# A change to a kernel

A Trainium2 kernel in raw Bass. Each change is traced through the code before it is run; then its result is given, and at the end why.

## The inputs

From the reference program:

~~~python
D_MODEL = 2048
BATCH = 1
SEQ = 256
DEPTH = 2
N_MIXERS = 2
N_POOL_LAYERS = (DEPTH + 1) // 2
N_ATTN_LAYERS = DEPTH // 2
EPS = 1e-6
POOL_WINDOWS = (2, 4, 8, 16)
N_POOL_GROUPS = 4
POOL_GROUP_DIM = D_MODEL // N_POOL_GROUPS
POOL_IN = 2 * D_MODEL
N_HEADS = 16
HEAD_DIM = D_MODEL // N_HEADS
ATTN_WIDTH = N_HEADS * HEAD_DIM
ROT_DIM = HEAD_DIM // 4
IDX_HEADS = 16
IDX_DIM = 64
IDX_ROT = IDX_DIM // 4
ROPE_THETA = 500000.0
TOP_K_MAX = 256
Q_BLOCK = 128
ATTN_SPLITS = (ATTN_WIDTH, 2 * ATTN_WIDTH, 3 * ATTN_WIDTH, 4 * ATTN_WIDTH,
               4 * ATTN_WIDTH + IDX_HEADS * IDX_DIM,
               4 * ATTN_WIDTH + IDX_HEADS * IDX_DIM + IDX_DIM)
ATTN_IN = 4 * ATTN_WIDTH + IDX_HEADS * IDX_DIM + IDX_DIM + IDX_HEADS
DEPTH_2 = 1
M_HEADS = 4
M_HEAD_DIM = 256
M_WIDTH = M_HEADS * M_HEAD_DIM
M_CHUNK = 128
CONV_WIDTH = 4
A_HEADS = 8
A_HEAD_DIM = 128
A_WIDTH = A_HEADS * A_HEAD_DIM
MOBA_BLOCK = 256
MOBA_TOPK = 3
ROPE_THETA_2 = 10000.0
D_FF = 4 * D_MODEL
def setup_inputs(seed=0):
    out = dict(first_inputs(seed))
    for name, value in second_inputs(seed + 1).items():
        if name != "x":
            out[name + "_2"] = value
    return out
def setup_inputs(seed=0):
    import zlib
    import numpy as np
    out = dict(_drawn_inputs(seed))
    spreads = {}
    factors = {'norm_g': 4.995, 'conv_b_2': 8.0, 'i_bias_2': 64.0}
    for name, (base, spread) in spreads.items():
        noise = np.random.default_rng([zlib.crc32(name.encode()), seed]).standard_normal(out[name].shape)
        drawn = base * np.exp(spread * noise) if base else spread * noise
        out[name] = __import__('jax').numpy.asarray(drawn.astype(out[name].dtype))
    for name, factor in factors.items():
        out[name] = (out[name] * factor).astype(out[name].dtype)
    return out
~~~

## The kernel

This version passes the check below. Parts that the changes do not touch are left out, as marked.

~~~python
from contextlib import ExitStack, contextmanager
import concourse.bass as bass
import numpy as np
from concourse import mybir
F32 = mybir.dt.float32
F32R = mybir.dt.float32r
I32 = mybir.dt.int32
ALU = mybir.AluOpType
ACT = mybir.ActivationFunctionType
P = 128
S = 256
NT = S // P
D = 2048
KC = D // P
NBLK = 512
KPC = 2
CPB = KC // KPC
RAW = 8
SPL = 4
AHEAD = 3
EPS = 1e-6
HD = 128
# ... lines 23 to 34 left out
C_ID, C_TRI, C_CUM, C_ONE, C_FRQ = 0, 128, 512, 640, 768
FRQ1, FRQI, FRQ2 = 16, 8, 64
C_ALL = C_FRQ + FRQ1 + FRQI + FRQ2
# ... lines 38 to 51 left out
RIDE = {u: 2 * KC + 2 * KC * (u - 2) for u in RIDERS.values()}
JOBS, SPLITS = {}, {}
def _jobs():
    n = s = 0
    for name, jobs, split in (
        ("norm0", 4, True), ("pool_v", 4, True), ("group", 4, True), ("norm1", 4, True), ("idx_q", 2, False),
# ... lines 58 to 74 left out
class Chain:
    def __init__(self, eng, sem):
        self.eng, self.sem, self.n, self.off = eng, sem, 0, 0
    def __call__(self, ins):
        ins.then_inc(self.sem, 1)
# ... lines 80 to 89 left out
def build(nc, x, c, positions, norm_g, mod_w, mod_b, pool_w_in, pool_w_grp, pool_scale, pool_w_out, attn_w_in,
# ... lines 91 to 93 left out
    with ExitStack() as ctx:
# ... lines 95 to 101 left out
        xa_hi, xa_lo = sb("xa_hi", [P, KC, S], F32R), sb("xa_lo", [P, KC, S], F32R)
        xb_hi, xb_lo = sb("xb_hi", [P, KC, S], F32R), sb("xb_lo", [P, KC, S], F32R)
        XA, XB = (xa_hi, xa_lo), (xb_hi, xb_lo)
        T = sb("T", [P, 4, 2 * D])
# ... lines 106 to 112 left out
        vec3 = sb("vec3", [P, 2 * KC])
# ... lines 114 to 116 left out
        csil = sb("csil", [P, KC])
        scl = sb("scl", [P, 2, KC])
        idx_w = sb("idx_w", [P, NT, IDX_HEADS])
        ifb = sb("ifb", [P, 8])
        small = sb("small", [P, 12, 8])
# ... lines 122 to 130 left out
        ps = ctx.enter_context(nc.psum_tensor("ps", [P, 8, 512], F32))
        ident, tri, cum = con[:, C_ID:C_ID + P], con[:, C_TRI:C_TRI + CAUS], con[:, C_CUM:C_CUM + P]
        ones, freqs = con[:, C_ONE:C_ONE + P], con[:, C_FRQ:C_ALL]
        def tok(i, cols=D, at=0):
            return T[:, i, at:at + NT * cols].rearrange("p (t n) -> p t n", t=NT)
        def feat(i, n=KC):
# ... lines 137 to 142 left out
        mod_acc = [sum_first[:, 0], sum_first[:, 1], wide[:], T[:, 0, 0:D], T[:, 0, D:2 * D], wide[:]]
# ... lines 144 to 158 left out
        gate_i, gate_u, gate_f, gate_w, cum_f, m_max, m_nmax, m_floor, m_e = (
            small[:, i, :].rearrange("p (t h) -> p t h", t=NT) for i in range(9))
        r_mix, r_ffn, r_out = (small[:, 11, 2 * i:2 * i + 2] for i in range(3))
        C_, G0, G1, PSC, MIXP, FFNP, CVB, MLN = (vec1[:, 16 * i:16 * i + 16] for i in range(8))
# ... lines 163 to 169 left out
        dve_step, act_step = sem("dve_step"), sem("act_step")
# ... lines 171 to 176 left out
        mod_sum, sum_taken, row_ready, row_stored = sem("mod_sum"), sem("sum_taken"), sem("row_ready"), sem("row_stored")
# ... lines 178 to 182 left out
        scl_ready, picked, qi_ready = sem("scl_ready"), sem("picked"), sem("qi_ready")
# ... lines 184 to 215 left out
        block = ctx.enter_context(nc.Block())
        @block.sync
        def _(sp):
            def load(src, b, j, B, first=False, cols=NBLK):
                if not first:
                    sp.wait_ge(lo_ready, B * CPB + (j + 1 - RAW))
                sp.dma_start(raw[:, j, :, 0:cols], src(b, j)).then_inc(landed[j], 16)
            def load_phase(name, cols=NBLK):
                B0, _, n = PHASES[name]
                src, u = SOURCES[name], RIDERS.get(name)
                for j in range(CPB):
# ... lines 227 to 236 stand in the diff
                            load(src, b, j, b + B0, cols=cols)
                            if u:
                                ride(u, b, j)
            sp.dma_start(con[:], consts).then_inc(in_landed, 16)
            for v, row, n, src in (
                (0, 0, 16, c[0]), (0, 16, 16, norm_g[0]), (0, 32, 16, norm_g[1]), (0, 48, 16, pool_scale[0]),
                (0, 64, 16, norm_mix_pre_2[0]), (0, 80, 16, norm_ffn_pre_2[0]), (0, 96, 16, conv_b_2[0]),
                (0, 112, 8, mlstm_norm_2[0]), (1, 0, 16, conv_w_2[0, 0]), (1, 16, 16, conv_w_2[0, 1]),
                (1, 32, 16, conv_w_2[0, 2]), (1, 48, 16, conv_w_2[0, 3]),
            ):
                sp.dma_start(stage[row:row + n, v, 0:P], src.rearrange("(r n) -> r n", n=P)).then_inc(vec_landed, 16)
            with nc.allow_non_contiguous_dma(reason="a position to a partition"):
                for i, pos in enumerate((positions, positions_2)):
                    sp.dma_start(posi[:, i, :], pos[0].rearrange("(t p) -> p t", p=P)).then_inc(in_landed, 16)
            for i, bias in enumerate((i_bias_2, f_bias_2)):
                sp.dma_start(ifb[:, 4 * i:4 * i + 4], bias[0:1, :].to_broadcast([P, 4])).then_inc(in_landed, 16)
            sp.dma_start(T0[:], x[0].rearrange("(t p) n -> p t n", p=P)).then_inc(x_landed, 16)
            mws = [mod_w[i].rearrange("(k p) (u n) -> p u k n", p=P, n=D) for i in range(2)]
            for u in range(2):
                for k in range(KC):
                    if u or k >= 4:
                        sp.wait_ge(mod_used, u * KC + k - 3)
                    sp.dma_start(mod_raw[:, k % 4, :], mws[0][:, u, k, :]).then_inc(mod_landed[k % 4], 16)
            def ride(u, b, j, first=False):
                if not first:
                    sp.wait_ge(mod_used, b * CPB + (RIDE[u] + j - 3))
                sp.dma_start(ride_raw[:, j % 4:j % 4 + 1, :],
                             mws[u // 3][:, u % 3, bass.ds(b * 4 + j // 2, 1), j % 2 * 1024:j % 2 * 1024 + 1024]
                             ).then_inc(ride_landed[j % 4], 16)
# ... lines 266 to 288 left out
            with sp.Fori(0, 3) as i:
# ... lines 290 to 294 left out
            for i in range(2 * NT):
                t, c0 = i % 2, i // 2 * (D // 2)
                sp.wait_ge(out_done, i + 1)
                sp.dma_start(out[0, t * P:(t + 1) * P, c0:c0 + D // 2], T3[:, t, c0:c0 + D // 2]
                             ).then_inc(out_stored, 16)
            sp.wait_ge(out_stored, 16 * 2 * NT)
        @block.gpsimd
        def _(pool):
# ... lines 303 to 306 left out
            def clear(u):
                nc.gpsimd.memset(mod_acc[u], 0.0).then_inc(acc_zero, 1)
# ... lines 309 to 311 left out
                pool.dma_start(mod_acc[u][0:1, :], mod_b[u // 3:u // 3 + 1, u % 3 * D:u % 3 * D + D]
# ... lines 313 to 315 left out
            pool.wait_ge(mod_used, 2 * KC)
            pool.dma_start(amat[:], windows).then_inc(amat_landed, 16)
            pool.wait_ge(tp_ready, JOBS["norm0"] + 4)
# ... lines 319 to 345 left out
        def _(act):
            step = Chain(act, act_step)
            def hi(B, o, cols=NBLK):
                lap = B + o // CPB
                act.wait_ge(landed[o % RAW], lap * 16 + 16)
                if not (isinstance(B, int) and B == 0 and o < SPL):
                    act.wait_ge(w_used, lap * CPB + (o % CPB + 1 - SPL))
                nc.scalar.copy(w_hi[:, o % SPL, :, 0:cols], raw[:, o % RAW, :, 0:cols]).then_inc(hi_ready, 1)
            def evac(dst, A, done, func=ACT.Copy, scale=None):
                act.wait_ge(w_used, done)
                if scale is not None:
                    for t in range(NT):
                        ins = nc.scalar.activation(dst[:, t, :], ps[:, bass.ds((A % 2) * 2 + t, 1), :]
                                                   .rearrange("p a n -> p (a n)"), func, scale=scale[:, t:t + 1])
                    ins.then_inc(acc_free, 1)
# ... lines 361 to 371 left out
            def blk(B, hooks=None, last=False, cols=NBLK):
                if hooks and AHEAD - 1 in hooks:
                    hooks[AHEAD - 1]()
                for o in range(AHEAD, CPB if last else CPB + AHEAD):
                    hi(B, o, cols if o < CPB else NBLK)
# ... lines 377 to 388 left out
            def root(i, n):
                act.wait_ge(ms_ready, i + 1)
                nc.scalar.activation(rs[:, 0:n], t8[:, 0:n], ACT.Sqrt).then_inc(root_ready, 1)
            def square(k, src, dst, junk):
                nc.scalar.activation(junk, src, ACT.Square, accum_out=dst).then_inc(sq_part, 1)
                act.wait_ge(sq_part, k + 1)
            def squares(k, b, junk, *srcs):
                for i, src in enumerate(srcs):
                    for t in range(NT):
                        square(k + (i * NT + t), src[:, t, :], ms_part[:, i, t, bass.ds(b, 1)], junk)
            def quarter(src, b):
                return src[:, :, bass.ds(b * NBLK, NBLK)]
            junk_a, junk_b = (X[1][:, 0:2, :].rearrange("p f t -> p (f t)") for X in (XA, XB))
            def feed(name, X, scale=None, shift=None):
                def group(g):
                    buf = (tmp[:], stage_f)[g % 2]
# ... lines 405 to 412 stand in the diff
                        for f in range(4):
                            ins = nc.scalar.activation(
                                buf[:, f, :], ps[:, p0 + f // 2, f % 2 * S:f % 2 * S + S], ACT.Identity,
                                bias=shift[:, 4 * g + f:4 * g + f + 1], scale=scale[:, 4 * g + f:4 * g + f + 1])
                        ins.then_inc(tp_evac, 1)
# ... lines 418 to 425 stand in the diff
            nc.scalar.activation(rot[:], rot[:], ACT.Sin).then_inc(rot_ready, 1)
            act.wait_ge(x_landed, 16)
# ... lines 428 to 435 stand in the diff
                evac(stage[:], A, B * CPB + CPB)
            pool_job = splits("pool_v", XB)
# ... lines 438 to 444 stand in the diff
            for o in range(AHEAD, CPB + AHEAD):
                hi(B0, o)
                if o in (4, 6, 8, 10):
                    g = (o - 4) // 2
                    act.wait_ge(tp_ready, jg + g)
                    evac(stage[:], A0 + g, B0 * CPB + 2 * g + 2)
                if o in (7, 9):
                    split(jg + (o - 7) // 2, sg + (o - 7) // 2, XA, (o - 7) // 2, tmp[:])
            def to_residual(name, job):
                def each(b, B, A):
                    act.wait_ge(tp_ready, job)
                    if COMBINED[name] or not isinstance(b, int):
# ... lines 457 to 462 stand in the diff
            phase("pool_out", to_residual("pool_out", JOBS["group"] + 4), pool_squares, at=4,
                  first={2: lambda: split(jg + 2, sg + 2, XA, 2, tmp[:]), 6: lambda: split(jg + 3, sg + 3, XA, 3, tmp[:])})
            pool_squares(3)
            root(1, NT)
            def to_stage(name, norm=None, scale=None):
                def each(b, B, A):
                    act.wait_ge(tp_ready, b + JOBS[name])
                    if norm:
                        act.wait_ge(x_ready, SPLITS[norm] + 4)
                    evac(stage[:], A, B * CPB + CPB, scale=scale)
                return each
            phase("idx_q", to_stage("idx_q", "norm1"), first=feed("norm1", XB, scl[:, 1, :], vec3[:, 16:32]))
            narrow("idx_kw", 80, JOBS["idx_kw"])
            def index_relu(b):
                act.wait_ge(staged, b + STAGED["qk"])
                for i in range(2):
                    act.wait_ge(sc_ready, b * 2 + (i + 1))
                    nc.scalar.activation(probs[:, i, :], ps[:, 6 + i, 0:CAUS], ACT.Relu).then_inc(relu_ready, 1)
            to_qk = to_stage("qk")
            B0, A0, n = PHASES["qk"]
            with act.Fori(0, n) as b:
                blk(b + B0, {8: lambda: index_relu(b)})
# ... lines 485 to 491 stand in the diff
            phase("gate", lambda b, B, A: evac(T3[:, :, bass.ds(b * NBLK, NBLK)], A, B * CPB + CPB, ACT.Silu))
            act.wait_ge(picked, 1)
            def copy_probs(h, i):
                act.wait_ge(pt_ready, h + 1)
                if i >= 2 or h >= DSA_HEADS:
                    act.wait_ge(pv_ready, h - 1)
                nc.scalar.copy(probs_t[:, i % 2, :], ps[:, 6 + i % 2, 0:CAUS]).then_inc(pt_copied, 1)
            def attention(h0, e0, heads, name, g0):
                for i in range(heads + 3):
                    if i < heads:
                        act.wait_ge(masked, h0 + i + 1)
                        for t, (a, z) in enumerate(((0, P), (P, CAUS))):
                            last = nc.scalar.activation(
                                probs[:, i % 2, a:z], probs[:, i % 2, a:z], ACT.Exp, bias=nmx[:, i % 2, t:t + 1],
                                scale=HD ** -0.5, accum_out=den[:, i % 4, t:t + 1])
# ... lines 507 to 530 left out
            phase("m_qk", to_stage("m_qk", scale=r_mix), conv_silu, at=9,
# ... lines 532 to 540 left out
            def decays():
# ... lines 542 to 545 left out
                nc.scalar.activation(m_floor, m_floor, ACT.Exp, scale=-1.0).then_inc(g_act, 1)
            B0, A0, n = PHASES["m_v"]
            act.wait_ge(res_done, 1)
            for b, hooks in enumerate(({3: forget_exp, 4: forget_log}, {9: decays})):
                blk(B0 + b, hooks)
                evac(m_v[:, :, b * NBLK:(b + 1) * NBLK], A0 + b, (B0 + b) * CPB + CPB, scale=r_mix)
# ... lines 552 to 563 left out
            phase("a_qk", to_stage("a_qk", scale=r_mix), first={4: mlstm_split(0), 6: mlstm_split(1)})
            phase("a_v", lambda b, B, A: evac(a_v[:, :, bass.ds(b * NBLK, NBLK)], A, B * CPB + CPB, scale=r_mix))
# ... lines 566 to 570 left out
            B0, A0, n = PHASES["branch"]
            def branch(b, first=False):
                B, A = b + B0, b * 2 + A0
                for o in range(AHEAD, CPB + AHEAD):
                    hi(B, o)
                    if o == 6:
                        if not first:
                            split(b + (JOBS["branch"] - 1), b + (SPLITS["branch"] - 1), XB, b - 1, tmp[:])
                        act.wait_ge(tp_ready, b + JOBS["branch"])
                        evac(stage[:], A, B * CPB + 4)
                act.wait_ge(x_ready, b + SPLITS["branch"])
                evac(tmp_t, A + 1, B * CPB + 8)
# ... lines 583 to 588 stand in the diff
                squares(b * NT + SQ["mix_out"], b, junk_a, quarter(T2, b))
            phase("mix_out", mix_out,
                  first={6: lambda: split(JOBS["branch"] + 3, SPLITS["branch"] + 3, XB, 3, tmp[:])})
            root(5, NT)
            for i in range(2 * NT):
                act.wait_ge(sum_ready, i + 1)
                t, c0 = i % 2, i // 2 * (D // 2)
                square(SQ["norm3"] + i, T3[:, t, c0:c0 + D // 2], ms_part[:, 1, t, i // 2:i // 2 + 1],
                       xa_lo[:, 0:4, :].rearrange("p f t -> p (f t)"))
            J, X0, C0 = JOBS["ffn"], SPLITS["ffn"], COMBINED["ffn"]
            def up(e, half, B, A, after=None):
                for h in range(2):
# ... lines 601 to 623 left out
                        split(e * 2 + (J + 3), e * 2 + (X0 + 3), XB, 2 * (1 - half) + 1, tmp[:])
                    take(0)
                blk(B, {6: mid, 10: lambda: take(1)})
                blk(B + 1, {6: lambda: take(2), 10: lambda: take(3)}, last=last)
                if last:
                    take(3)
            up(0, 0, FB, FA, after="norm")
            up(1, 1, FB + 2, FA + 2, after="up")
            dn(0, 0, FB + 4, FA + 4)
            with act.Fori(0, 3) as i:
                up(i * 2 + 2, 0, i * 8 + (FB + 6), i * 12 + (FA + 8))
# ... lines 635 to 640 stand in the diff
        @block.vector
        def _(dve):
            step = Chain(dve, dve_step)
            tt, ts, stt = nc.vector.tensor_tensor, nc.vector.tensor_scalar, nc.vector.scalar_tensor_tensor
            def lo(B, o, cols=NBLK):
                dve.wait_ge(hi_ready, (B + o // CPB) * CPB + (o % CPB + 1))
                part = slice(0, cols)
                tt(w_lo[:, o % SPL, :, part], raw[:, o % RAW, :, part], w_hi[:, o % SPL, :, part].bitcast(F32),
                   ALU.subtract).then_inc(lo_ready, 1)
            def blk(B, hooks=None, last=False, cols=NBLK, ride=None, b=None, ride_to=CPB + AHEAD):
                if hooks and AHEAD - 1 in hooks:
                    hooks[AHEAD - 1]()
                for o in range(AHEAD, CPB if last else CPB + AHEAD):
                    lo(B, o, cols if o < CPB else NBLK)
                    if ride and o < ride_to:
                        rider(ride, b, o)
                    if hooks and o in hooks:
                        hooks[o]()
            def phase(name, each=None, out=None, low=None, per=0, first=None):
                B0, A0, n = PHASES[name]
                u = RIDERS.get(name)
                if u and name != "pool_v":
                    for o in range(AHEAD):
                        rider(u, 0, o)
                blk(B0, first, ride=u, b=0)
                if each:
                    each(0, A0)
                if n > 1:
                    def hooks(b):
                        return {5: lambda: out(b - 1), 6: lambda: low(b - 1)} if out else None
                    with step.loop(1, n - 1 if u else n, per) as b:
                        blk(b + B0, hooks(b), ride=u, b=b)
                        if each:
                            each(b, b + A0)
                    if u:
                        blk(n - 1 + B0, hooks(n - 1), ride=u, b=n - 1, ride_to=CPB)
                        if each:
                            each(n - 1, n - 1 + A0)
            def leave(n, dst, scale=None, shift=None, bank=None):
                dve.wait_ge(tp_ready, n + 1)
                p0 = job_bank(n) if bank is None else bank
                src = ps[:, p0:p0 + 2, :].rearrange("p b (f t) -> p (b f) t", t=S)
                if scale is None:
                    nc.vector.tensor_copy(dst, src).then_inc(tp_evac, 1)
                elif shift is None:
                    tt(dst, src, scale.unsqueeze(2).to_broadcast([P, 4, S]), ALU.mult).then_inc(tp_evac, 1)
                else:
                    step(tt(dst, src, scale.unsqueeze(2).to_broadcast([P, 4, S]), ALU.mult))
                    tt(dst, dst, shift.unsqueeze(2).to_broadcast([P, 4, S]), ALU.add).then_inc(tp_evac, 1)
# ... lines 690 to 694 left out
            def outs(name, X, scale=None):
                def out(b):
                    leave(b + JOBS[name], tmp[:], None if scale is None else scale[:, bass.ds(b * 4, 4)])
                return out, lambda b: low_part(b + SPLITS[name], X, b, tmp[:])
            def newton(i, y, m, n):
                q = small[:, 9, 0:n]
# ... lines 701 to 704 left out
                step(ts(q, q, -0.5, 1.5, ALU.mult, ALU.add))
                step(tt(y, y, q, ALU.mult))
            def rstd(i, n, width, squares):
                dve.wait_ge(sq_part, squares)
                ts(t8[:, 0:n], ms[:, 0:n], 1.0 / width, EPS, ALU.mult, ALU.add).then_inc(ms_ready, 1)
                newton(i, rs[:, 0:n], t8[:, 0:n], n)
            def sum_parts(dst, k, n=4):
                part = ms_part[:, k]
                if n == 4:
                    step(tt(part[:, :, 0:2], part[:, :, 0:2], part[:, :, 2:4], ALU.add))
                step(tt(dst, part[:, :, 0], part[:, :, 1], ALU.add))
# ... lines 716 to 719 left out
            def feed(name, X, scale=None):
                bufs = (tmp[:], stage_f)
                def out(g):
                    if scale is not None:
                        leave(JOBS[name] + g, bufs[g % 2], scale[:, 4 * g:4 * g + 4])
# ... lines 725 to 735 left out
            def rotate(src, heads, half, at):
# ... lines 737 to 748 left out
                step(tt(x2, x2, tb, ALU.add))
# ... lines 750 to 758 left out
            for dst, turn in ((cos, 0.25), (sin, 0.0)):
                step(ts(turns, ang, 1.0 / (2 * np.pi), turn, ALU.mult, ALU.add))
                step(ts(turns, turns, MAGIC, None, ALU.add))
                step(ts(turns, turns, MAGIC, None, ALU.subtract))
                step(stt(dst, turns, -TWO_PI[0], ang, ALU.mult, ALU.add))
                for part in TWO_PI[1:]:
                    step(stt(dst, turns, -part, dst, ALU.mult, ALU.add))
                step(ts(dst, dst, 2 * np.pi * turn, PI_CLAMP, ALU.add, ALU.min))
# ... lines 767 to 773 left out
            for u in range(2):
                dve.wait_ge(bias_landed, 16 * u + 16)
                for k in range(KC):
                    dve.wait_ge(mod_landed[k % 4], 16 * (4 * u + k // 4 + 1))
                    stt(mod_acc[u], mod_raw[:, k % 4, :], csil[:, k:k + 1], mod_acc[u], ALU.mult, ALU.add
                        ).then_inc(mod_used, 1)
                    dve.wait_ge(mod_used, u * KC + k + 1)
                if u == 0:
                    rstd(0, NT, D, NT)
                    to_diag(rs)
            def rider(u, b, o):
                if o == 0 and isinstance(b, int):
                    dve.wait_ge(bias_landed, 16 * u + 16)
                c0 = b * CPB + (o % CPB + o // CPB * CPB)
                at = o % 2 * 1024
                lap = b * 2 + (2 * KC // 16 * 4 * (u - 2) + o // 4 + 1)
                dve.wait_ge(ride_landed[o % 4], lap * 16)
                acc = mod_acc[u][:, at:at + 1024]
# ... lines 792 to 810 stand in the diff
            phase("pool_v", None, out, low, first={**hooks, 2: first_riders})
            phase("pool_gate", first={5: lambda: out(3), 6: lambda: low(3)})
            B0, A0, _ = PHASES["group"]
            gout, glow = outs("group", XA, PSC)
            for o in range(AHEAD, CPB + AHEAD):
                lo(B0, o)
                if o in (4, 6, 8, 10):
                    g = (o - 4) // 2
                    dve.wait_ge(acc_free, A0 + g + 1)
                    tt(stage[:], stage[:], T1[:, :, NBLK * g:NBLK * g + NBLK], ALU.mult).then_inc(staged, 1)
                if o in (7, 9):
                    gout((o - 7) // 2)
# ... lines 823 to 827 left out
            def add_residual(name, k, dst):
                def each(b, A):
# ... lines 830 to 837 left out
                    ins = tt(dst[:, :, cols], dst[:, :, cols], stage[:], ALU.add)
                    if k == 1:
                        ins.then_inc(combined, 1)
                    else:
                        step(ins)
                        tt(stage[:], T0[:, :, cols], final_w[:, cols].unsqueeze(1).to_broadcast([P, NT, NBLK]),
                           ALU.mult).then_inc(staged, 1)
                return each
            phase("pool_out", add_residual("pool_out", 1, T2), per=1,
                  first={2: group_rest, 5: lambda: gout(3), 6: lambda: glow(3)})
            dve.wait_ge(sq_part, SQ["norm1"] + 8)
# ... lines 849 to 855 stand in the diff
                dve.sem_inc(staged, 1)
            def qi_out(b):
                leave(b + JOBS["idx_q"], qi_t[:, bass.ds(b * 4, 4), :])
            phase("idx_q", index_q, qi_out, lambda b: None, per=7, first=feed("norm1", XB))
            blk(PHASES["idx_kw"][0], {5: lambda: qi_out(1)}, cols=80)
            def kw_out():
                n = JOBS["idx_kw"]
                dve.wait_ge(tp_ready, n + 1)
                src = ps[:, 4, 0:2 * P].rearrange("p (t n) -> p t n", t=NT)
                step(nc.vector.tensor_copy(stage[:, :, 0:80], src[:, :, 0:80]))
                dve.sem_inc(tp_evac, 1)
# ... lines 867 to 882 left out
            def index_scores(b):
                for i in range(2):
                    dve.wait_ge(relu_ready, b * 2 + (i + 1))
                    for t, (a, z) in enumerate(((0, P), (P, CAUS))):
                        step(stt(score[:, a:z], probs[:, i, a:z], idx_w[:, t, bass.ds(b * 2 + i, 1)], score[:, a:z],
                                 ALU.mult, ALU.add))
            def carry():
                nc.vector.tensor_copy(small[:, 10, 0:1], posf[:, 0, 0:1])
# ... lines 891 to 911 left out
            step(tt(pick[:], score, tri, ALU.add))
            dve.sem_inc(picked, 1)
            def attention(h0, e0, heads, name, g0, mask, gate):
                for i in range(heads + 2):
                    if i < heads:
# ... lines 917 to 920 left out
                        for t, (a, z) in enumerate(((0, P), (P, CAUS))):
                            step(nc.vector.tensor_tensor_reduce(
                                out=probs[:, b, a:z], in0=ps[:, 4 + b, a:z], in1=mask[:, a:z], scale=1.0,
                                scalar=FAR, op0=ALU.add, op1=ALU.max, accum_out=mx[:, b, t:t + 1]))
                        ts(nmx[:, b, :], mx[:, b, :], -(HD ** -0.5), None, ALU.mult).then_inc(masked, 1)
                    if i >= 6 and i % 4 == 2 and i < heads:
                        n = (i - 6) // 4
                        leave(JOBS[name] + n, x_tmp, bank=2)
                    if i >= 6 and i % 4 == 3 and i < heads:
                        low_part(SPLITS[name] + (i - 7) // 4, XA, g0 + (i - 7) // 4, x_tmp)
                    if 2 <= i < heads + 2:
# ... lines 932 to 938 left out
                        for t in range(NT):
# ... lines 940 to 942 left out
                            else:
                                step(stt(dst, src, rden[:, b, t:t + 1], gate[:, t, j * HD:j * HD + HD],
# ... lines 945 to 948 left out
            def rest(name, n, g, bank):
                return {5: lambda: leave(JOBS[name] + n, x_tmp, bank=bank),
# ... lines 951 to 955 left out
            def output_rstd():
# ... lines 957 to 964 left out
                ts(m2, m2, 1.0 / D, EPS, ALU.mult, ALU.add).then_inc(ms_ready, 1)
# ... lines 966 to 970 left out
            def first_output(t):
                step(stt(T2[:, t, :], T0[:, t, :], r_out[:, t:t + 1], final_w, ALU.mult, ALU.mult))
                if t:
                    dve.sem_inc(res_done, 1)
            def conv(b, f):
# ... lines 976 to 979 left out
                col = b * 4 + f
                w = [vec2[:, bass.ds(col + 16 * k, 1)] for k in range(4)]
                step(ts(tmp[:, f, :], u, w[3], CVB[:, bass.ds(col, 1)], ALU.mult, ALU.add))
                for k in range(3):
                    lag = 3 - k
                    step(stt(tmp[:, f, lag:S], u[:, 0:S - lag], w[k], tmp[:, f, lag:S], ALU.mult, ALU.add))
# ... lines 986 to 994 left out
            def log_gates():
                dve.wait_ge(tp_ready, JOBS["m_if"] + 1)
                src = ps[:, 6, 0:16].rearrange("p (t n) -> p t n", t=NT)
                for k, dst in ((0, gate_i), (1, gate_f)):
                    step(tt(dst, src[:, :, 4 * k:4 * k + 4], r_mix.unsqueeze(2).to_broadcast([P, NT, 4]), ALU.mult))
                    step(tt(dst, dst, ifb[:, 4 * k:4 * k + 4].unsqueeze(1)
                            .to_broadcast([P, NT, 4]), ALU.add))
# ... lines 1002 to 1006 left out
            def forget_one():
                dve.wait_ge(g_act, 1)
                step(ts(gate_w, gate_u, 1.0, None, ALU.add))
                dve.sem_inc(g_in, 1)
                step(ts(cum_f, gate_w, -1.0, 1e-30, ALU.add, ALU.max))
# ... lines 1012 to 1027 left out
            def exponents():
                dve.wait_ge(g_mm, 2)
                dve.wait_ge(res_stored, 32)
                for h in range(M_HEADS):
                    for t, (a, z) in enumerate(((0, P), (P, CAUS))):
                        at = h % 2 * S
                        step(nc.vector.tensor_tensor_reduce(
                            out=m_dec[:, h, a:z], in0=ps[:, 4 + h // 2, at:at + z - a], in1=tri[:, a:z], scale=1.0,
                            scalar=0.0, op0=ALU.add, op1=ALU.max, accum_out=m_max[:, t, h:h + 1]))
                step(ts(m_nmax, m_max, -1.0, None, ALU.mult))
                step(tt(m_floor, m_max, cum_f, ALU.add))
# ... lines 1039 to 1044 left out
            for i in range(M_HEADS + 2):
                if i < M_HEADS:
# ... lines 1047 to 1049 left out
                    for t, (a, z) in enumerate(((0, P), (P, CAUS))):
                        step(nc.vector.tensor_tensor_reduce(
                            out=probs[:, i % 2, a:z], in0=ps[:, 4 + i % 2, a:z], in1=m_dec[:, i, a:z], scale=S ** -0.5,
                            scalar=0.0, op0=ALU.mult, op1=ALU.add, accum_out=den[:, i % 2, t:t + 1]))
# ... lines 1054 to 1067 left out
            def mlstm_stage(n):
                if n:
                    dve.wait_ge(tp_ready, JOBS["mlstm"] + n)
                for t in range(NT):
                    for h in range(2):
                        j = 2 * n + h
                        step(stt(stage[:, t, h * S:h * S + S], m_num[:, j, t, :],
# ... lines 1075 to 1077 left out
            def mlstm_out(n):
                leave(JOBS["mlstm"] + n, x_tmp, MLN[:, 4 * n:4 * n + 4], bank=6)
# ... lines 1080 to 1102 left out
            def branch(b, first=False):
                B, A = b + B0, b * 2 + A0
                cols = bass.ds(b * NBLK, NBLK)
                for o in range(AHEAD, CPB + AHEAD):
                    lo(B, o)
# ... lines 1108 to 1116 left out
                tt(stage[:], stage[:], tmp_t, ALU.add).then_inc(staged, 1)
# ... lines 1118 to 1132 left out
            def add_scaled(src, done):
                for i in range(2 * NT):
                    t, c0 = i % 2, i // 2 * (D // 2)
                    dst = T3[:, t, c0:c0 + D // 2]
                    stt(dst, src[:, t, c0:c0 + D // 2], rs[:, t:t + 1], dst, ALU.mult, ALU.add).then_inc(done, 1)
# ... lines 1138 to 1156 left out
            def dn(e, half, B, A, last=False):
                def add(q):
                    dve.wait_ge(acc_free, A + (q + 1))
                    cols = slice(q * NBLK, q * NBLK + NBLK)
                    y = T1[:, :, cols]
                    tt(y, y, stage[:], ALU.add).then_inc(combined, 1)
# ... lines 1163 to 1166 left out
                def mid():
                    if not last:
                        low_part(e * 2 + (X0 + 3), XB, 2 * (1 - half) + 1, tmp[:])
                    add(0)
                blk(B, {5: (lambda: None) if last else (lambda: leave(e * 2 + (J + 3), tmp[:])),
                        6: mid, 10: lambda: add(1)})
                blk(B + 1, {6: lambda: add(2), 10: lambda: add(3)}, last=last)
                if last:
                    add(3)
# ... lines 1176 to 1189 left out
        def _(pe):
            mm = nc.tensor.matmul
            def chunk(B, j, X, k0, A, first, last):
                pe.wait_ge(lo_ready, B * CPB + (j + 1))
                bank = (A % 2) * 2
                for k in range(KPC):
                    for t in range(NT):
                        x_hi, x_lo = (v[:, k0 + k, t * P:(t + 1) * P] for v in X)
                        h, l = (w[:, j % SPL, k, :] for w in (w_hi, w_lo))
                        dst = ps[:, bank + t, :]
                        mm(dst, x_hi, h, start=first and k == 0, stop=False)
                        mm(dst, x_hi, l, start=False, stop=False)
                        ins = mm(dst, x_lo, h, start=False, stop=last and k == KPC - 1)
                ins.then_inc(w_used, 1)
            def narrow(name, X, cols, hooks):
# ... lines 1205 to 1207 left out
                for j in range(CPB):
                    pe.wait_ge(lo_ready, B * CPB + (j + 1))
                    for k in range(KPC):
                        x_hi, x_lo = (v[:, KPC * j + k, :] for v in X)
                        h, l = (w[:, j % SPL, k, 0:cols] for w in (w_hi, w_lo))
                        mm(dst, h, x_hi, start=j == 0 and k == 0, stop=False)
                        mm(dst, l, x_hi, start=False, stop=False)
                        ins = mm(dst, h, x_lo, start=False, stop=j == CPB - 1 and k == KPC - 1)
                    ins.then_inc(w_used, 1)
                    if j in hooks:
                        hooks[j]()
            def turn_back(name, cols, dst, width):
                pe.wait_ge(acc_free, PHASES[name][1] + 1)
                pe.wait_ge(tp_evac, JOBS[name])
                for t in range(NT):
                    ins = nc.tensor.transpose(dst[:, t * width:t * width + cols], stage[0:cols, 0, t * P:(t + 1) * P],
                                              ident[0:cols, 0:cols])
                ins.then_inc(tp_ready, 1)
# ... lines 1226 to 1244 left out
            def job(n, src, ready, value, bank=None):
                pe.wait_ge(ready, value)
                if bank is not None or not isinstance(n, int):
# ... lines 1248 to 1250 left out
                p0 = job_bank(n) if bank is None else bank
                for f in range(4):
                    for t in range(NT):
                        at = f % 2 * S + t * P
                        dst, part = ps[:, p0 + f // 2, at:at + P], src[:, t, f * P:(f + 1) * P]
                        if ready is xn_ready:
                            ins = mm(dst, part, rs_diag[:, t, :], start=True, stop=True)
                        else:
                            ins = nc.tensor.transpose(dst, part, ident)
                ins.then_inc(tp_ready, 1)
# ... lines 1261 to 1263 left out
                src = src[:, :, g * NBLK:(g + 1) * NBLK]
                if name == "norm3":
                    job(JOBS[name] + g, src, sum_ready, g // 2 * 2 + 2)
                else:
                    job(JOBS[name] + g, src, xn_ready, i + 1)
            def feed(name, i, src):
                def start():
                    norm_job(name, i, src, 0)
                    norm_job(name, i, src, 1)
                return {-1: start, 1: lambda: norm_job(name, i, src, 2), 3: lambda: norm_job(name, i, src, 3)}
            pe.wait_ge(vec_landed, 16 * 12)
            pe.wait_ge(in_landed, 16 * 5)
            nc.tensor.transpose(ps[:, 4, 0:120], stage[0:120, 0, 0:P], ident[0:120, 0:120])
            nc.tensor.transpose(ps[:, 5, 0:64], stage[0:64, 1, 0:P], ident[0:64, 0:64]).then_inc(vec_tp, 1)
            def total(u, bank, col):
                pe.wait_ge(mod_used, RIDE[u] + 2 * KC if u >= 2 else KC * (u + 1))
# ... lines 1280 to 1285 stand in the diff
                for q in range(4):
                    ins = mm(ps[0:rows, 4 + q, :], ones[:, 0:rows], mod_acc[u][:, q * NBLK:(q + 1) * NBLK],
                             start=True, stop=True)
                ins.then_inc(mod_sum, 1)
            total(0, 2, 0)
            hooks = feed("norm0", 0, T0)
            pe.wait_ge(vec_done, 1)
            hooks.pop(-1)()
            total(1, 2, KC)
            def pool(b):
                n = b + JOBS["pool_v"]
                pe.wait_ge(acc_free, b + (PHASES["pool_v"][1] + 1))
                pe.wait_ge(tp_evac, n)
                p0 = job_bank(n)
                for f in range(4):
                    for u in range(NT):
                        ins = mm(ps[:, p0 + f // 2, f % 2 * S:f % 2 * S + S],
                                 stage[:, u, f * P:(f + 1) * P], amat[:, bass.ds(b, 1), u, :].rearrange("p a t -> p (a t)"),
                                 start=u == 0, stop=u == NT - 1)
                ins.then_inc(tp_ready, 1)
            pe.wait_ge(amat_landed, 16)
            phase("pool_v", XA, pool, first=hooks, ready=SPLITS["norm0"])
            phase("pool_gate", XA, first={3: lambda: pool(3)})
            pe.wait_ge(tp_evac, JOBS["pool_v"] + 4)
            total_gate(2, P)
            B0, A0, _ = PHASES["group"]
            pe.wait_ge(x_ready, SPLITS["pool_v"] + 4)
            group_job = stage_job("group")
            for j in range(CPB):
                if j % 2 == 0:
                    pe.wait_ge(acc_free, A0 + j // 2 - 1)
                chunk(B0, j, XB, KPC * j, A0 + j // 2, j % 2 == 0, j % 2 == 1)
                if j == 5:
                    pe.wait_ge(sum_taken, 1)
                if j in (5, 7):
                    group_job((j - 5) // 2)
            phase("pool_out", XA, first={-1: lambda: group_job(2), 3: lambda: group_job(3)}, ready=SPLITS["group"])
            pe.wait_ge(tp_evac, JOBS["group"] + 4)
# ... lines 1324 to 1330 stand in the diff
            idx_q_job, qk_job = stage_job("idx_q"), stage_job("qk")
            phase("idx_q", XB, idx_q_job, first=hooks, ready=SPLITS["norm1"])
            narrow("idx_kw", XB, 80, {3: lambda: idx_q_job(1)})
            def ki_job():
                pe.wait_ge(staged, STAGED["idx_kw"] + 1)
                pe.wait_ge(tp_evac, JOBS["idx_kw"])
                for t in range(NT):
                    ins = nc.tensor.transpose(ps[:, 6, t * P:(t + 1) * P], stage[:, t, 0:P], ident)
                ins.then_inc(tp_ready, 1)
            def index_scores(b):
                pe.wait_ge(qi_ready, b + 1)
                if not isinstance(b, int):
                    pe.wait_ge(relu_ready, b * 2)
                for i in range(2):
                    rows = slice(i * 64, i * 64 + 64)
                    for t, (a, z) in enumerate(((0, P), (P, CAUS))):
                        ins = mm(ps[:, 6 + i, a:z], qi_now[rows, t * P:(t + 1) * P], ki_t[rows, 0:z - a],
                                 start=True, stop=True)
                    ins.then_inc(sc_ready, 1)
# ... lines 1350 to 1361 left out
            def attention(h0, e0, heads, name, q, k, v, ready, value, free, rows_of=1, width=HD):
                for i in range(heads + 3):
                    if i < heads:
# ... lines 1365 to 1367 left out
                        for t, (a, z) in enumerate(((0, P), (P, CAUS))):
                            for r in range(rows_of):
                                ins = mm(ps[:, 4 + i % 2, a:z], q(i, r)[:, t * P:(t + 1) * P], k(i, r)[:, 0:z - a],
                                         start=r == 0, stop=r == rows_of - 1)
                        ins.then_inc(lg_ready, 1)
                    if 1 <= i <= heads:
# ... lines 1374 to 1377 left out
                        for dst, src in ((0, 0), (P, P), (2 * P, 2 * P)):
                            ins = nc.tensor.transpose(ps[:, 6 + b, dst:dst + P], probs[:, b, src:src + P], ident)
                        ins.then_inc(pt_ready, 1)
                    if name and i >= 6 and i % 4 == 2 and i < heads:
                        n = (i - 6) // 4
                        job(JOBS[name] + n, stage, staged, STAGED[name] + n + 1, bank=2)
                    if 2 <= i < heads + 2:
# ... lines 1385 to 1390 left out
                        mm(ps[:, b, 0:width], probs_t[:, b, 0:P], v(i - 2, 0), start=True, stop=True)
                        mm(ps[:, b, width:2 * width], probs_t[:, b, P:2 * P], v(i - 2, 0), start=True, stop=False)
                        mm(ps[:, b, width:2 * width], probs_t[:, b, 2 * P:CAUS], v(i - 2, 1), start=False, stop=True
# ... lines 1394 to 1397 left out
            def rest(name, n):
                return {3: lambda: job(JOBS[name] + n, stage, staged, STAGED[name] + n + 1, bank=4)}
# ... lines 1400 to 1407 left out
            def cumulate():
                pe.wait_ge(g_in, 3)
                mm(ps[:, 6, 0:4], cum, gate_f[:, 0, :], start=True, stop=True)
                mm(ps[:, 6, 4:8], cum, gate_f[:, 1, :], start=True, stop=False)
                mm(ps[:, 6, 4:8], ones, gate_f[:, 0, :], start=False, stop=True).then_inc(g_mm, 1)
            def spread():
                pe.wait_ge(g_in, 4)
                for h in range(M_HEADS):
                    for t in range(NT):
                        at = h % 2 * S + t * P
                        ins = mm(ps[:, 4 + h // 2, at:at + P], ones, m_diag[:, t, h, :], start=True, stop=True)
                ins.then_inc(g_mm, 1)
# ... lines 1420 to 1428 left out
            def mlstm_job(n):
                return lambda: job(JOBS["mlstm"] + n, stage, staged, STAGED["mlstm"] + n + 1, bank=6)
# ... lines 1431 to 1489 left out
def shape_constants():
# ... lines 1491 to 1499 left out
    col = C_FRQ
    for theta, width, half in ((500000.0, 32, FRQ1), (500000.0, 16, FRQI), (10000.0, 128, FRQ2)):
        con[:, col:col + half] = theta ** (-np.arange(half) * 2.0 / width)
        col += half
    win = np.zeros((len(WINDOWS), S, S), np.float64)
    for g, w in enumerate(WINDOWS):
        for t in range(S):
            lo = max(t + 1 - w, 0)
            win[g, lo:t + 1, t] = 1.0 / (t + 1 - lo)
# ... lines 1509 to 1529 left out
~~~

## The check

Each version is built for the chip and then run in the instruction-level simulator with its race detector on. The run must end, and the outputs must be finite and agree with the reference within bounds. A version can fail by a data race, a semaphore race, a deadlock, NaN or inf, wrong values, a read of memory that it has not written, or a refusal by the build. The simulator fills memory that was never written with NaN and refuses most reads of bytes that still belong to an earlier tile. The race detector takes semaphore waits and drains, with what follows from them, as order. Queue order serves between TensorE's matmuls and transposes, except in the row-tile case below; on another engine it does not order a compute instruction's write after an earlier compute instruction's read, whatever the distance. It also counts as data races, when nothing orders them, two engines on one PSUM bank and 32-partition quadrant, reads included; two matmuls from different row tiles of one tiling mode into one bank and quadrant; and two Pool instructions in which different Q7 cores both read or both write the same 16 partitions, the cores being counted from each operand's start partition. A wait on an engine's compute instruction covers its earlier compute instructions. Most reads of SBUF or PSUM bytes last written under another tensor's name are refused, padding included.

## Change 1, to the kernel above

~~~diff
--- before.py
+++ after.py
@@ -227,10 +227,12 @@
                     load(src, 0, j, B0, first=B0 == 0, cols=cols)
                     if name == "v" and j == 0:
                         sp.wait_ge(qi_ready, 8)
-                    if u == 2 and j == 0:
-                        sp.wait_ge(scl_ready, 1)
-                    if u:
-                        ride(u, 0, j, first=u == 2 and j < 4)
+                    if u and B0:
+                        ride(u, 0, j)
+                if B0 == 0:
+                    sp.wait_ge(scl_ready, 2)
+                    for j in range(CPB):
+                        ride(u, 0, j, first=j < 4)
                 if n > 1:
                     with sp.Fori(1, n) as b:
                         for j in range(CPB):
@@ -405,8 +407,8 @@
                     if shift is not None:
                         n = JOBS[name] + g
                         act.wait_ge(tp_ready, n + 1)
-                        if g == 0:
-                            act.wait_ge(scl_ready, 1 if name == "norm0" else 2)
+                        if name == "norm0" or g == 0:
+                            act.wait_ge(scl_ready, min(g + 1, 2) if name == "norm0" else 3)
                         if g >= 2:
                             act.wait_ge(x_ready, SPLITS[name] + g - 1)
                         p0 = job_bank(n)
@@ -418,8 +420,14 @@
                     split(JOBS[name] + g, SPLITS[name] + g, X, g, buf)
                 def start():
                     group(0)
+                    if name == "norm0":
+                        hi(0, 1)
                     group(1)
+                    if name == "norm0":
+                        hi(0, 2)
                 return {2: start, 3: lambda: group(2), 5: lambda: group(3)}
+            def load_sqrt(i):
+                nc.scalar.activation(small[:, 10, i:i + 1], ones[:, 0:1], ACT.Sqrt)
             act.wait_ge(vec_done, 1)
             nc.scalar.activation(csil[:], C_, ACT.Silu).then_inc(csil_ready, 1)
             act.wait_ge(sin_in, 1)
@@ -428,8 +436,7 @@
             for t in range(NT):
                 square(t, T0[:, t, :], ms[:, t:t + 1], xb_lo[:, 0:8, :].rearrange("p f t -> p (f t)"))
             root(0, NT)
-            for o in range(AHEAD):
-                hi(0, o)
+            hi(0, 0)
             def pool_v(b, B, A):
                 act.wait_ge(tp_ready, b + JOBS["pool_v"])
                 act.wait_ge(x_ready, SPLITS["norm0"] + 4)
@@ -438,7 +445,7 @@
             phase("pool_v", pool_v, pool_job, first=feed("norm0", XA, scl[:, 0, :], vec3[:, 0:16]))
             phase("pool_gate", lambda b, B, A: evac(T1[:, :, bass.ds(b * NBLK, NBLK)], A, B * CPB + CPB, ACT.Silu),
                   first={6: lambda: pool_job(3)})
-            act.wait_ge(mod_sum, 3)
+            act.wait_ge(mod_sum, 4)
             nc.scalar.copy(wide[:].rearrange("p (b n) -> p b n", b=4), ps[:, 4:8, :]).then_inc(sum_taken, 1)
             B0, A0, _ = PHASES["group"]
             jg, sg = JOBS["group"], SPLITS["group"]
@@ -457,6 +464,7 @@
                         act.wait_ge(combined, b + COMBINED[name])
                     evac(stage[:], A, B * CPB + CPB)
                 return each
+            load_sqrt(1)
             def pool_squares(b):
                 act.wait_ge(combined, b + 1)
                 squares(b * NT + SQ["norm1"], b, junk_b, quarter(T2, b))
@@ -485,7 +493,7 @@
                 to_qk(b, b + B0, b + A0)
             act.wait_ge(res_stored, 16)
             phase("v", lambda b, B, A: evac(T2[:, :, bass.ds(b * NBLK, NBLK)], A, B * CPB + CPB))
-            act.wait_ge(mod_sum, 6)
+            act.wait_ge(mod_sum, 7)
             nc.scalar.copy(wide[0:1, :].rearrange("p (b n) -> p b n", b=4), ps[0:1, 4:8, :]).then_inc(row_ready, 1)
             act.wait_ge(row_ready, 1)
             act.dma_start(gate_row, wide[0:1, :]).then_inc(row_stored, 16)
@@ -583,6 +591,7 @@
             branch(0, first=True)
             with act.Fori(1, n) as b:
                 branch(b)
+            load_sqrt(2)
             def mix_out(b, B, A):
                 evac(T2[:, :, bass.ds(b * NBLK, NBLK)], A, B * CPB + CPB)
                 act.wait_ge(acc_free, A + 1)
@@ -635,6 +644,7 @@
                 dn(i * 2 + 1, 1, i * 8 + (FB + 8), i * 12 + (FA + 10))
                 up(i * 2 + 3, 1, i * 8 + (FB + 10), i * 12 + (FA + 14))
                 dn(i * 2 + 2, 0, i * 8 + (FB + 12), i * 12 + (FA + 16))
+            load_sqrt(3)
             dn(7, 1, FB + 30, FA + 44, last=True)
             last_squares(3)
             root(7, NT)
@@ -792,19 +802,22 @@
                 stt(acc, ride_raw[:, o % 4, :], csil[:, bass.ds(b * 4 + o // 2, 1)], acc, ALU.mult, ALU.add
                     ).then_inc(mod_used, 1)
                 dve.wait_ge(mod_used, c0 + (RIDE[u] + 1))
-            def shift_scale(i, u):
-                dve.wait_ge(mod_sum, u + 2)
+            def shift_scale(i, sums, part=slice(0, KC)):
+                dve.wait_ge(mod_sum, sums)
                 bank = 2 if i == 0 else 6
-                step(nc.vector.tensor_copy(vec3[:, 16 * i:16 * i + 16], ps[:, bank, 0:KC]))
-                step(stt(scl[:, i, :], ps[:, bank, KC:2 * KC], 1.0, (G0, G1)[i], ALU.add, ALU.mult))
+                shift, scale = ps[:, bank, 0:KC], ps[:, bank, KC:2 * KC]
+                step(nc.vector.tensor_copy(vec3[:, 16 * i:16 * i + 16][:, part], shift[:, part]))
+                step(stt(scl[:, i, part], scale[:, part], 1.0, (G0, G1)[i][:, part], ALU.add, ALU.mult))
                 dve.sem_inc(scl_ready, 1)
-            shift_scale(0, 0)
-            for o in range(AHEAD):
-                lo(0, o)
+            shift_scale(0, 2, slice(0, 4))
+            shift_scale(0, 3, slice(4, KC))
+            lo(0, 0)
             hooks = feed("norm0", XA)
             first_low = hooks[2]
             def first_riders():
                 first_low()
+                lo(0, 1)
+                lo(0, 2)
                 for o in range(AHEAD):
                     rider(2, 0, o)
             out, low = outs("pool_v", XB)
@@ -849,7 +862,7 @@
             sum_parts(ms[:, 0:NT], 0)
             rstd(1, NT, D, SQ["norm1"] + 8)
             to_diag(rs)
-            shift_scale(1, 3)
+            shift_scale(1, 6)
             def index_q(b, A):
                 dve.wait_ge(acc_free, A + 1)
                 rotate(stage[:], 8, FRQI, FRQ1)
@@ -1280,6 +1293,8 @@
                 for f in range(KC):
                     ins = mm(ps[:, bank, col + f:col + f + 1], mod_acc[u][:, f * P:(f + 1) * P], ones[:, 0:1],
                              start=True, stop=True)
+                    if u == 1 and f == 3:
+                        ins.then_inc(mod_sum, 1)
                 ins.then_inc(mod_sum, 1)
             def total_gate(u, rows):
                 pe.wait_ge(mod_used, RIDE[u] + 2 * KC)
@@ -1324,7 +1339,7 @@
             total(3, 6, 0)
             total(4, 6, KC)
             norm_job("norm1", 1, T2, 0)
-            pe.wait_ge(scl_ready, 2)
+            pe.wait_ge(scl_ready, 3)
             norm_job("norm1", 1, T2, 1)
             hooks = feed("norm1", 1, T2)
             hooks.pop(-1)
~~~

### Trace

1. Hunks in order.
- Sync, `load_phase`: the rides of the first block move after all eight raw loads, behind `scl_ready` 2. This touches `ride_raw` and `ride_landed`.
- Scalar, `feed`: waits become `scl_ready` 1, then 2, for norm0 and 3 for norm1. `hi(0, 1)` and `hi(0, 2)` move between the groups, and `load_sqrt` is defined.
- Scalar: only `hi(0, 0)` stays ahead of the phase.
- Scalar: the `mod_sum` wait goes 3 to 4, and later 6 to 7.
- Scalar: `load_sqrt(1)`, `(2)` and `(3)` write `small[:, 10, i]`.
- Vector: `shift_scale` takes a sum count and a column part. It runs twice on bank 2, for columns 0:4 and 4:16. `lo(0, 1)` and `lo(0, 2)` move into `first_riders`.
- Vector: the norm1 call waits for 6.
- Tensor: `total(1, 2, KC)` gains an increment of `mod_sum` at f == 3. The `scl_ready` wait goes 2 to 3.

2. Count of `mod_sum`. `total(0, 2, 0)` gives 1. `total(1, 2, KC)` gives 2 at f == 3 and 3 at f == 15. `total_gate(2, P)` gives 4, `total(3, ...)` 5, `total(4, ...)` 6 and the last gate 7. The waits 4, 6 and 7 agree. All increments come from one engine, whose matmuls complete in program order, so no wait can be met by a different increment.

3. Count of `scl_ready`. The two norm0 calls give 1 and 2, and `shift_scale(1, 6)` gives 3. ACT's group 0 waits 1, groups 1 to 3 wait 2, norm1 waits 3, PE waits 3 and SP waits 2. The counts are consistent.

4. Does ACT read scale columns before they are written? Group 0 reads `scl[:, 0, 0:4]` and `vec3[:, 0:4]`, which the first call writes before its `sem_inc`. Each write goes through `step`. Group 1 reads columns 4:8 after value 2. The second call's SBUF writes cover 4:16 and are disjoint from group 0's read.

5. Is there a cycle in the new start order? DVE runs both `shift_scale` calls on PE sums alone, then `lo(0, 0)`, which needs ACT's `hi(0, 0)`. ACT issues that before group 0. ACT then runs group 0, `hi(0, 1)`, group 1 and `hi(0, 2)`. DVE runs `first_low` for the early groups and then `lo(0, 1)` and `lo(0, 2)`, which need hi counts 2 and 3. PE transposes norm0 groups 0 and 1 by hand: `hooks.pop(-1)()` stands before `total(1, 2, KC)`. Nothing in that order depends on a later item. The inner bodies of `split` and `low_part` are left out, but the printed order shows no cycle.

6. Rides. The eight raw loads have `first=True`, so none waits. SP then waits for `scl_ready` 2, which DVE raises without any ride. The rides with j < 4 do not wait, and j ≥ 4 waits on `mod_used` raised by `rider(2, 0, o)`. DVE issues those riders after `first_low`, whose inputs need raw chunks 0 to 2 at most, already issued. No hang is visible. Value 2 needs `mod_sum` 3, hence all `mod_used` of u = 0 and 1, so the buffer is as free as under the old wait.

7. `load_sqrt`: it reads `ones[:, 0:1]`, a constant already landed, and writes `small[:, 10, 1]`, `[.., 2]` and `[.., 3]`. `carry` writes column 0 of that row. `r_mix` and its kin use row 11 and `newton` uses row 9. Each column is written once and no printed line reads it. Operands are fp32 in SBUF, legal for ACT.

8. The riskiest part is the split sum on bank 2. PE issues, for u = 1, sixteen matmuls into `ps[:, 2, 16 + f:17 + f]`. At f == 3 it carries `mod_sum` to 2. The matmuls f = 4 to 15 follow with no wait between them; the loop body has only `mm` and the conditional increment. DVE meanwhile executes `shift_scale(0, 2, slice(0, 4))`: `dve.wait_ge(mod_sum, 2)`, then `tensor_copy` from `ps[:, 2, 0:4]`, then `stt` reading `ps[:, 2, 16:20]`.

9. Are the DVE reads ordered with f = 4 to 15? The wait at 2 covers `total(0)` and f = 0 to 3 only. Those later matmuls are not before the read, since they raise no value until 3. They are not after it either, because PE waits on nothing DVE signals within the loop of `total`. The columns are disjoint (16:20 against 20:32), but all lie in the same 2 KiB bank, and both sides touch all 128 partitions, hence all four quadrants. The Trainium skill's PSUM page states that a TensorE write and a VectorE read on one bank × quadrant collide whatever the address, with wrong data and an error, and that the guard must be by bank × quadrant.

10. Could an earlier line keep it safe? Before the change the read waited on `mod_sum` 2, which then meant both totals complete, so bank 2 was quiet. Now value 2 means one quarter of the second total. The second call, with value 3, is safe, because it follows f == 15. The first is not. No handshake is printed between the f == 3 matmul and the f == 4 matmul.

11. Other bank users: ACT's group 0 reads the norm0 job bank. PE wrote that before `total(1, ...)`, and the totals use bank 2. The job_bank body is not printed, but the change does not alter it. For norm1, `shift_scale(1, 6)` reads bank 6 after both totals complete, as its count of 6 shows.

12. Weighing: the semaphore counts, the start order and the table preloads close. The first DVE read of bank 2 against PE's matmuls f = 4 to 15 is unordered on every schedule and occurs near the start of the kernel, ahead of any output. The race detector counts two engines on one bank and quadrant, so a data race on PSUM bank 2 is the forecast.

Verdict before the run: it fails with a data race (chance of passing: 4 in 100).

### Result

The version failed with a data race.

~~~text
PsumBankConflict: PSUM bank conflict (core 0): DVE READ(ps) and the earlier PE WRITE(ps) both use PSUM bank 2, partitions 0-31, and nothing orders them: the earlier instruction is PE instruction #47 and engine DVE is only synchronized with PE instructions through #38.
Prior Instruction I-9816 :  PE Matmult out=[dt.float32@ps_set+1052:[[4096, 128], [1, 1]]] in=[dt.float32@con_set+640:[[856, 128], [1, 1]], dt.float32@T_set+15872:[[16384, 128], [1, 128]]] start_tensor_calc=True stop_tensor_calc=True tile_size=(128, 128) tile_position=(0, 0) 
Current Instruction I-5901 : DVE TensorCopy wait:S[mod_sum]>=2 out=[dt.float32@vec3_set:[[32, 128], [1, 4]]] in=[dt.float32@ps_set+1024:[[4096, 128], [1, 4]]]  update:S[dve_step]++1
~~~

## Trying a fix

Step 9 found this. The DVE copy reads `ps_set+1024`, bank 2 column 0, after `mod_sum` 2, PE #38 (f = 3). PE #47 writes `ps_set+1052`, column 28, hence f = 12. PE must hold f = 4 until the first `shift_scale` raises `scl_ready` to 1.

~~~diff
--- before.py
+++ after.py
@@ -1296,4 +1296,5 @@
                     if u == 1 and f == 3:
                         ins.then_inc(mod_sum, 1)
+                        pe.wait_ge(scl_ready, 1)
                 ins.then_inc(mod_sum, 1)
             def total_gate(u, rows):
~~~

Both first reads of bank 2 precede `scl_ready` 1, so f = 4 to 15 now follow them, and the second call still waits for `mod_sum` 3. No cycle arises: the first call needs only `mod_sum` 2, raised before the new wait. No count changes. What remains is a fault hidden so far, in the moved rides, the moved `hi` and `lo` calls, or the writes to `small` row 10, where some lines are left out. Chance of passing: 85 in 100.

The patched version passed the check.

The pass confirms that holding f = 4 to 15 until `scl_ready` 1 orders the bank; the patched version was not run on a chip. It cures the fault. What it gives up is any overlap of those twelve matmuls with the first `shift_scale`, whose early start stays. The hidden fault that the forecast allowed for, resting on left-out lines, did not show. The printed lines show no second place to mend.

## Why change 1 failed

The rule, in the check's text and the Trainium skill's PSUM page, is that two engines on one bank and 32-partition quadrant must be ordered, reads included, even where the columns differ.

The original kernel had no increment at f == 3, so its wait for 2 meant that both totals were complete.

By the PSUM page, a chip would be harmed too whenever the accesses overlap in time: an error and wrong data (not run).

The trace in hindsight. The forecast was right, and by the real cause. Steps 8 to 10 decided it, and they hold. Recounted, `mod_sum` runs 1 to 7 and `scl_ready` runs 1 to 3, as steps 2 and 3 say.

Step 5 rested partly on the left-out bodies of `split` and `low_part`, and step 11 on the left-out `job_bank`. The patched version keeps the early hi/lo order, the moved rides and the `load_sqrt` writes, so its pass settles those doubts for the check.

To carry over. When a semaphore increment is moved into the middle of a run of matmuls so that a reader can start early, check which PSUM banks the remaining matmuls write: disjoint columns do not help if the early reader touches the same bank and quadrant and nothing orders its read with those matmuls.
